# A change to a kernel

A Trainium2 kernel in Tile for eight cores. Each change is traced through the code before it is run; then its result is given, and at the end why.

## The inputs

From the reference program:

~~~python
D_MODEL = 1024
BATCH = 1
SEQ = 512
DEPTH = 2
GRID_W = 64
CTX_LEN = 256
N_MIXERS = 2
BLOCK = 128
WINDOW = 128
HEAD_DIM = 64
A_HEADS = D_MODEL // HEAD_DIM
A_KV_HEADS = max(1, A_HEADS // 8)
B_HEADS = D_MODEL // (2 * HEAD_DIM)
D_FF = 4 * D_MODEL
N_MOD = 6
ROPE_BASE = 10000.0
LN_EPS = 1e-5
SUBLN_EPS = 1e-5
NEG_INF = -1e30
DEEPNORM_ALPHA = (2 * DEPTH) ** 0.25
DEEPNORM_BETA = (8 * DEPTH) ** -0.25
N_A_LAYERS = (DEPTH + 1) // 2
N_B_LAYERS = DEPTH // 2
kernel_name = 'hybrid_swa_sink_diffattn_dit_block'
_drawn_inputs = setup_float32
def setup_float32(seed: int = 0) -> dict:
    key = jax.random.key(0)
    ks = jax.random.split(key, 32)
    D = D_MODEL
    f32 = jnp.float32
    def nrm(k, shape, fan_in, gain=1.0):
        return jax.random.normal(k, shape, f32) * (gain * fan_in ** -0.5)
    def small(k, shape, s):
        return jax.random.normal(k, shape, f32) * s
    return {
        'x': jax.random.normal(ks[0], (BATCH, SEQ, D), f32),
        'c': jax.random.normal(ks[1], (BATCH, D), f32),
        'ctx': jax.random.normal(ks[2], (BATCH, CTX_LEN, D), f32),
        'c_ctx': jax.random.normal(ks[3], (D,), f32),
        'w_ada': nrm(ks[4], (DEPTH, D, N_MOD * D), D, 0.5),
        'b_ada': small(ks[5], (DEPTH, N_MOD * D), 0.02),
        'ln1_g': 1.0 + small(ks[6], (DEPTH, D), 0.05),
        'ln1_b': small(ks[7], (DEPTH, D), 0.02),
        'ln2_g': 1.0 + small(ks[8], (DEPTH, D), 0.05),
        'ln2_b': small(ks[9], (DEPTH, D), 0.02),
        'a_wq': nrm(ks[10], (N_A_LAYERS, D, A_HEADS * HEAD_DIM), D),
        'a_wk': nrm(ks[11], (N_A_LAYERS, D, A_KV_HEADS * HEAD_DIM), D),
        'a_wv': nrm(ks[12], (N_A_LAYERS, D, A_KV_HEADS * HEAD_DIM), D),
        'a_wo': nrm(ks[13], (N_A_LAYERS, A_HEADS * HEAD_DIM, D), A_HEADS * HEAD_DIM, DEEPNORM_BETA),
        'a_sink': small(ks[14], (N_A_LAYERS, A_HEADS), 1.0),
        'b_wq': nrm(ks[15], (N_B_LAYERS, D, B_HEADS * 2 * HEAD_DIM), D),
        'b_wk': nrm(ks[16], (N_B_LAYERS, D, B_HEADS * 2 * HEAD_DIM), D),
        'b_wv': nrm(ks[17], (N_B_LAYERS, D, B_HEADS * 2 * HEAD_DIM), D),
        'b_wo': nrm(ks[18], (N_B_LAYERS, B_HEADS * 2 * HEAD_DIM, D), B_HEADS * 2 * HEAD_DIM, DEEPNORM_BETA),
        'b_lq1': small(ks[19], (N_B_LAYERS, HEAD_DIM), 0.1),
        'b_lk1': small(ks[20], (N_B_LAYERS, HEAD_DIM), 0.1),
        'b_lq2': small(ks[21], (N_B_LAYERS, HEAD_DIM), 0.1),
        'b_lk2': small(ks[22], (N_B_LAYERS, HEAD_DIM), 0.1),
        'b_subln_g': 1.0 + small(ks[23], (N_B_LAYERS, 2 * HEAD_DIM), 0.05),
        'mlp_w1': nrm(ks[24], (DEPTH, D, D_FF), D),
        'mlp_w2': nrm(ks[25], (DEPTH, D_FF, D), D_FF, DEEPNORM_BETA),
    }
def setup_float32(seed=0):
    import zlib
    import numpy as np
    out = dict(_drawn_inputs(seed))
    spreads = {}
    factors = {'ctx': 2.971,
     'b_ada': 3.228,
     'a_wq': 5.559,
     'a_wk': 5.555,
     'a_sink': 8.0,
     'b_lq1': 8.0,
     'b_lk1': 8.0,
     'b_lq2': 8.0,
     'b_lk2': 8.0,
     'b_subln_g': 8.0}
    for name, (base, spread) in spreads.items():
        noise = np.random.default_rng([zlib.crc32(name.encode()), seed]).standard_normal(out[name].shape)
        drawn = base * np.exp(spread * noise) if base else spread * noise
        out[name] = __import__('jax').numpy.asarray(drawn.astype(out[name].dtype))
    for name, factor in factors.items():
        out[name] = (out[name] * factor).astype(out[name].dtype)
    return out
def setup_inputs():
    return {k: jnp.asarray(v).astype(jnp.bfloat16) for k, v in setup_float32(0).items()}
~~~

## The kernel

This version passes the check below. Parts that the changes do not touch are left out, as marked.

~~~python
import math
import ml_dtypes
import numpy as np
import concourse.bass as bass
from concourse import mybir
from concourse.libnrt import (
    PhysicalAddress,
    get_dma_mask_from_physical,
    logical_to_physical_core_id,
)
BF = mybir.dt.bfloat16
F32 = mybir.dt.float32
ALU = mybir.AluOpType
ACT = mybir.ActivationFunctionType
AX = mybir.AxisListType
PE = mybir.EngineType.PE
DVE = mybir.EngineType.DVE
ACTE = mybir.EngineType.Activation
POOL = mybir.EngineType.Pool
ALL = ("core_a", "core_b", "hbm")
GROUPS = [list(range(8))]
ALPHA = 4.0 ** 0.25
EPS = 1e-5
LAM_INIT = 0.8 - 0.6 * math.exp(-0.3)
KT = 8
TX = 64
TC = 32
T = TX + TC
def input_shard_spec():
    return {
        "c": (None, ALL),
        "c_ctx": (ALL,),
        "w_ada": (None, ALL, None),
        "mlp_w1": (None, None, ("core_b", "hbm")),
        "mlp_w2": (None, ("core_b", "hbm"), None),
    }
# ... lines 37 to 47 left out
        own = slice(64 * r, 64 * r + 64)
# ... lines 49 to 56 left out
def _shared_table():
    out = np.zeros((128, 4, 128), np.float32)
    out[:, 0] = np.eye(128)
    out[:, 1] = 1.0 / 1024.0
    for m in range(128):
        if m % 64 < 32:
            out[m + 32, 2, m] = -1.0
        else:
            out[m - 32, 2, m] = 1.0
        out[(m + 64) % 128, 3, m] = 1.0
    return out.reshape(128, 512).astype(ml_dtypes.bfloat16)
def _sink_table():
    out = np.zeros((16, 268), np.float32)
    p = np.arange(128)
    for h in range(16):
        out[h, 0:128] = (h // 2) % 2 == (p // 64)
        out[h, 128:256] = (h // 2) % 4 == (p // 32)
        out[h, 256 + 4 * (h % 2) + h // 4] = 1.0
        out[h, 264 + 2 * (h % 2) + h // 8] = 1.0
    return out.astype(ml_dtypes.bfloat16)
def kernel(tc, ins, outs):
    nc = tc.nc
    ins = {k: v[tuple(slice(None) for _ in v.shape)] for k, v in ins.items()}
# ... lines 80 to 89 left out
    ):
        phase0 = tc.sbuf_pool(name="p0", bufs=1)
        p0 = phase0.__enter__()
        pid = nc.sync.partition_id()
        def mm_bank():
            return pm.tile([128, 512], F32, name="mm")
        def mm_bank_bf():
            return pm.tile([128, 1024], BF, name="mmb", tag="mm")
        c2 = p0.tile([128, 2], BF, name="c2")
        nc.scalar.dma_start(out=c2[:, 0:1], in_=ins["c"].rearrange("o p -> p o"), allow_slow_non_contiguous=True)
        nc.scalar.dma_start(out=c2[:, 1:2], in_=ins["c_ctx"].unsqueeze(1), allow_slow_non_contiguous=True)
        ada = [wp.tile([128, 6144], BF, name="ada0", tag="w")]
        nc.sync.dma_start(out=ada[0][:, 0:2048], in_=ins["w_ada"][0, :, 0:2048])
        vr = p0.tile([128, 2, 128], BF, name="vr")
        tab = sb.tile([128, 512], BF, name="tab")
        ident, avg, perm, swap = (tab[:, 128 * i : 128 * i + 128] for i in range(4))
        nc.scalar.dma_start(out=tab[:], in_=shared_tab[:, :])
        nc.scalar.dma_start(out=vr[0:96, 0, :], in_=ins["b_ada"].rearrange("l (r p) -> (l r) p", p=128))
        mhalf = sb.tile([128, 1], F32, name="mhalf")
        nc.vector.memset(mhalf[:], -0.5)
        cf = p0.tile([128, 2], F32, name="cf")
        ce = p0.tile([128, 2], F32, name="ce")
        scb = sb.tile([128, 2], BF, name="scb")
# ... lines 113 to 117 left out
        xr = wp.tile([128, 6, 1024], BF, name="xr", tag="w")
# ... lines 119 to 123 left out
        wkv = p0.tile([128, 2, KT, 128], BF, name="wkv")
# ... lines 125 to 128 left out
        def after(ins_, dep):
            tc.add_manual_dep(
                ins_.ins,
                dep.ins.name,
                mybir.DependencyInfo(mybir.DependencyClass.Sync, mybir.DependencyReason.DATA),
                reason="load order",
            )
        def follow(ins_, dep):
            tc.add_manual_dep(
                ins_.ins,
                dep.ins.name,
                mybir.DependencyInfo(mybir.DependencyClass.NoSync, mybir.DependencyReason.DATA),
                reason="issue order",
            )
        def stream(dst, src, gate=None):
            d = nc.sync.dma_start(out=dst, in_=src, allow_slow_non_contiguous=True)
            if len(issued) >= 4:
                after(d, issued[-4])
            if gate is not None:
                after(d, gate)
            issued.append(d)
        def load_w(src, gate=None):
            w = wp.tile([128, KT, 1024], BF, name="w", tag="w")
            v = src.rearrange("(k p) n -> p k n", p=128)
            for k in range(0, KT, 2):
                stream(w[:, k : k + 2, :], v[:, k : k + 2, :], gate)
            return w
        mods = sb.tile([128, 2, 48, 2], F32, name="mods")
        bT = sb.tile([128, 96], F32, name="bT")
        vT = sb.tile([128, 65], F32, name="vT")
        def mod_chunks(parts, defer=False):
# ... lines 160 to 162 left out
            def products(a, b):
                for o in range(a, min(b, len(chunks))):
                    l, ch = chunks[o]
                    nc.tensor.matmul(
                        ps[:, 2 * o : 2 * o + 2],
                        ada[l][:, ch * 128 : ch * 128 + 128],
                        scb[:],
                        start=True,
                        stop=True,
                    )
            def exchange():
                mine = p0.tile([128, n], F32, name=f"mm{n}")
                ev = p0.tile([128, 8, n], F32, name=f"me{n}")
                nc.vector.tensor_copy(mine[:], ps[:, 0:n])
                with tc.collective(replica_groups=GROUPS, shared_outs=[ev[:]], sems=1) as cc:
                    inc = cc.remote_dma_broadcast_einops(ev[:], mine[:], remote_sem=cc.sems[0], repeat="R p f -> S p R f")
                    cc.wait_inc(cc.sems[0], inc, acquire=[ev[:]])
                    trig = cc.last_trigger
                return ev, trig
# ... lines 182 to 205 left out
        def transpose_vecs():
            ps = mm_bank_bf()
            nc.tensor.transpose(ps[:, 0:96], vr[0:96, 0, :], ident[0:96, 0:96])
            nc.vector.tensor_copy(bT[:], ps[:, 0:96])
# ... lines 210 to 212 left out
        ctab = sb.tile([128, 1280], BF, name="ctab")
# ... lines 214 to 217 left out
        ada.append(wp.tile([128, 6144], BF, name="ada1", tag="w"))
# ... lines 219 to 221 left out
        w1 = load_w(ins["mlp_w1"][0])
        def mod(l, m):
            return mods[:, l, m * 8 : m * 8 + 8, :]
        def lnv(i, l):
            return vT[:, 16 * i + 8 * l : 16 * i + 8 * l + 8]
        xT = p0.tile([128, KT, 640], BF, name="xT")
        oT = p0.tile([128, KT, T], BF, name="oTown")
        def transpose_rows(src, dst, n, eng):
            ps = mm_bank_bf()
            v = ps[:, 0 : 8 * n].rearrange("p (k t) -> p k t", k=8)
            for k in range(8):
                nc.tensor.transpose(v[:, k, :], src[:, k * 128 : k * 128 + 128], ident[0:n, 0:n])
            if eng == 0:
                nc.vector.tensor_copy(dst, v)
            else:
                nc.scalar.copy(dst, v)
# ... lines 238 to 242 left out
        A0 = p0.tile([128, 8, 2], F32, name="A0")
# ... lines 244 to 246 left out
        hO = p0.tile([128, KT, T], BF, name="hO")
        def modulate(dst, src, k, j, eng=None):
            (eng or nc.vector).tensor_scalar(
                out=dst, in0=src, scalar1=A0[:, k, j : j + 1], scalar2=sh0[:, k, j : j + 1], op0=ALU.mult, op1=ALU.add
            )
# ... lines 252 to 263 left out
        for j, sl in enumerate((slice(0, TX), slice(TX, T))):
# ... lines 265 to 274 left out
        stab = p0.tile([16, 268], BF, name="stab")
        nc.gpsimd.dma_start(out=stab[:], in_=sink_tab[:, :])
        sinkc = p0.tile([16, 1], BF, name="sinkc")
        nc.gpsimd.dma_start(out=sinkc[:], in_=ins["a_sink"].rearrange("o h -> h o"), allow_slow_non_contiguous=True)
        lqk = p0.tile([128, 4, 64], BF, name="lqk")
        for i, n in enumerate(("b_lq1", "b_lk1", "b_lq2", "b_lk2")):
            nc.gpsimd.dma_start(out=lqk[:, i, :], in_=ins[n][0].partition_broadcast(128))
        cosw, coso = ctab[:, 0:384], ctab[:, 384:448]
        sinw, sino = ctab[:, 448:832], ctab[:, 832:896]
        mask = ctab[:, 896:1280]
        kM = [[p0.tile([128, 640], BF, name=f"kM{hh}{g}") for g in range(2)] for hh in range(2)]
        qM = [p0.tile([128, 8, TX], BF, name=f"qM{hh}") for hh in range(2)]
# ... lines 287 to 294 left out
        kT = p0.tile([128, 640], BF, name="kT")
# ... lines 296 to 299 left out
        vS = p0.tile([128, 5, 128], BF, name="vS")
# ... lines 301 to 313 left out
        kraw = p0.tile([128, 384], BF, name="kraw")
        nc.vector.tensor_copy(kT[:, 0:256], ps_c[:, 0:256])
        nc.vector.tensor_copy(kraw[:], ps_w[:, 0:384])
        ps = mm_bank()
        nc.tensor.matmul(ps[:, 0:384], perm, kraw[:], start=True, stop=True)
        krs = p0.tile([128, 384], BF, name="krs")
# ... lines 320 to 322 left out
        for lo, hi in ((0, 256), (256, 640)):
            ps = mm_bank()
            nc.tensor.matmul(ps[:, 0 : hi - lo], swap, kT[:, lo:hi], start=True, stop=True)
            for hh in range(2):
                hs = slice(64 * hh, 64 * hh + 64)
                nc.vector.tensor_copy(kM[hh][hh][hs, lo:hi], kT[hs, lo:hi])
                nc.scalar.copy(kM[hh][1 - hh][hs, lo:hi], ps[hs, 0 : hi - lo])
        def rope_own(raw, dsts, ncol):
            ps = mm_bank()
            v = ps[:, 0 : 8 * ncol].rearrange("p (i t) -> p i t", i=8)
            nc.tensor.matmul(v, perm, raw, start=True, stop=True)
            rs = wk.tile([128, 8, ncol], BF, name="rs")
            rc = wk.tile([128, 8, ncol], BF, name="rc")
            cb = coso.unsqueeze(1).to_broadcast([128, 8, ncol])
            sbb = sino.unsqueeze(1).to_broadcast([128, 8, ncol])
            nc.vector.tensor_tensor(out=rs[:], in0=v, in1=sbb, op=ALU.mult)
            nc.vector.tensor_tensor(out=rc[:], in0=raw, in1=cb, op=ALU.mult)
            for dst, hs in dsts:
                nc.vector.tensor_tensor(out=dst, in0=rs[hs], in1=rc[hs], op=ALU.add)
        full_p = slice(0, 128)
        qraw = p0.tile([128, 8, TX], BF, name="qraw")
        qc = p0.tile([128, 8, TC], BF, name="qc")
# ... lines 345 to 357 left out
        ps = mm_bank_bf()
        nc.tensor.transpose(ps[:, 0:65], vr[0:65, 1, :], ident[0:65, 0:65])
        nc.vector.tensor_copy(vT[:], ps[:, 0:65])
        sr = p0.tile([16, 12], BF, name="sr")
        nc.vector.tensor_tensor(out=sr[:], in0=stab[:, 256:268], in1=sinkc[:].to_broadcast([16, 12]), op=ALU.mult)
        attT = p0.tile([128, 8, T], BF, name="attT")
        zcol = p0.tile([16, 1], BF, name="zcol")
        nc.gpsimd.memset(zcol[:], -1e30)
        def att_scores(un):
            kind, i, hh = un
            lo = 64 * hh
            S = pS.tile([128, 2, 512], F32, name="S")
# ... lines 370 to 383 left out
            P = wk.tile([128, 2, 322], BF, name="P", bufs=4)
            m = wk.tile([128, 4], F32, name="sm", bufs=6)
# ... lines 386 to 391 left out
        def att_transposes(un, P):
# ... lines 393 to 406 left out
            PT = wk.tile([128, 640], BF, name="PT", bufs=3)
# ... lines 408 to 411 left out
        def att_values(un, PT, m, oS):
            kind, i, hh = un
            g = i // 2 if kind else i
            nt = 5 if kind else 2
            po = mm_bank()
            for j in range(nt):
                nc.tensor.matmul(
                    po[:, 0:64],
                    PT[:, j * 128 : j * 128 + 128],
                    vS[:, j, 64 * g : 64 * g + 64],
                    start=j == 0,
                    stop=j == nt - 1,
                )
            nc.vector.tensor_scalar(
                out=oS[:, 64 * hh : 64 * hh + 64], in0=po[:, 0:64], scalar1=m[:, 3:4], scalar2=None, op0=ALU.mult
            )
            if hh:
                pt = mm_bank_bf()
                nc.tensor.transpose(pt[:, 0:128], oS[:], ident)
                a = 2 if kind else 4
                dst = attT[:, 2 * i : 2 * i + 2, 0:TX] if kind else attT[:, 4 * i : 4 * i + 4, TX:T]
                return nc.scalar.copy(dst, pt[:, 0:128].rearrange("p (a t) -> p a t", a=a))
        units = [(k, i, hh) for k, i in ((0, 0), (0, 1), (1, 0), (1, 1), (1, 2), (1, 3)) for hh in range(2)]
        sc, tr = {}, {}
        oS = None
        sc[0], sc[1] = att_scores(units[0]), att_scores(units[1])
        for n in range(len(units) + 1):
# ... lines 439 to 450 left out
            if n:
                un = units[n - 1]
                if un[2] == 0:
                    oS = wk.tile([128, 128], BF, name="oS", bufs=2)
                att_last = att_values(un, tr.pop(n - 1), sc.pop(n - 1)[1], oS)
        m_finish(m_ev)
        lp = p0.tile([128, 2, 64], F32, name="lp")
        ls = p0.tile([128, 2], F32, name="ls")
        nlam = sb.tile([128, 1], F32, name="nlam")
        for t in range(2):
            nc.gpsimd.tensor_tensor(out=lp[:, t], in0=lqk[:, 2 * t], in1=lqk[:, 2 * t + 1], op=ALU.mult)
        nc.vector.tensor_reduce(out=ls[:], in_=lp[:], axis=AX.X, op=ALU.add)
        nc.scalar.activation(out=ls[:], in_=ls[:], func=ACT.Exp)
        nc.vector.tensor_tensor(out=nlam[:], in0=ls[:, 1:2], in1=ls[:, 0:1], op=ALU.subtract)
        nc.vector.tensor_scalar(out=nlam[:], in0=nlam[:], scalar1=-LAM_INIT, scalar2=None, op0=ALU.add)
        def tri(v2, name):
            t = sb.tile([128, 8, 3], F32, name=name)
            nc.gpsimd.tensor_copy(t[:, :, 0:2], v2[:, :, 0:1].to_broadcast([128, 8, 2]))
            nc.gpsimd.tensor_copy(t[:, :, 2:3], v2[:, :, 1:2])
            return t
        def bc(v3, n3):
            return v3[:, :, 0:n3].unsqueeze(3).to_broadcast([128, 8, n3, 32])
        def ln_affine(name, gl, bl, sc, sh, tn):
            A = sb.tile([128, 8, 2], F32, name=name + "A")
            B = sb.tile([128, 8, 2], F32, name=name + "B")
            nc.gpsimd.tensor_scalar(out=A[:], in0=sc, scalar1=1.0, scalar2=None, op0=ALU.add)
            nc.gpsimd.tensor_tensor(out=B[:], in0=A[:], in1=bl.unsqueeze(2).to_broadcast([128, 8, 2]), op=ALU.mult)
            nc.gpsimd.tensor_tensor(out=B[:], in0=B[:], in1=sh, op=ALU.add)
            nc.gpsimd.tensor_tensor(out=A[:], in0=A[:], in1=gl.unsqueeze(2).to_broadcast([128, 8, 2]), op=ALU.mult)
            A3, B3 = tri(A[:], name + "A3"), tri(B[:], name + "B3")
            fA = sb.tile([128, 8, T], BF, name=name + "fA", tag="fullA", bufs=2)
            fB = sb.tile([128, 8, T], BF, name=name + "fB", tag="fullB", bufs=2)
            for f, v in ((fA, A3), (fB, B3)):
                cp = nc.scalar.copy(
                    f[:, :, 0:tn].rearrange("p m (a u) -> p m a u", u=32), bc(v, tn // 32)
                )
                tc.add_manual_dep(
                    cp.ins,
                    att_last.ins.name,
                    mybir.DependencyInfo(mybir.DependencyClass.NoSync, mybir.DependencyReason.DATA),
                    reason="after the attention",
                )
            return fA, fB
        def res_affine(name, gl, bl):
            A = sb.tile([128, 8, 1], F32, name=name + "A")
            B = sb.tile([128, 8, 1], F32, name=name + "B")
            nc.gpsimd.tensor_scalar(out=A[:, :, 0], in0=gl, scalar1=ALPHA, scalar2=None, op0=ALU.mult)
            nc.gpsimd.tensor_scalar(out=B[:, :, 0], in0=bl, scalar1=ALPHA, scalar2=None, op0=ALU.mult)
            return A, B
        def add_residual(banks, gate3, xa, y, t):
            tmp = wk.tile([128, 8, t], F32, name="artmp")
            per = 8 // len(banks)
            for b in range(len(banks)):
                sl = slice(per * b, per * b + per)
                gated(tmp[:, sl, :], banks, gate3, b, t)
                nc.vector.tensor_tensor(out=y[:, sl, 0, :], in0=tmp[:, sl, :], in1=xa[:, sl, :], op=ALU.add)
                last = nc.scalar.activation(out=y[:, sl, 1, :], in_=y[:, sl, 0, :], func=ACT.Square)
            return last
        def gated(dst, banks, gate3, b, t):
            per = 8 // len(banks)
            nc.vector.tensor_tensor(
                out=dst.rearrange("p m (a u) -> p m a u", u=32),
                in0=banks[b][:, 0 : per * t].rearrange("p (m a u) -> p m a u", m=per, u=32),
                in1=bc(gate3, t // 32)[:, per * b : per * b + per],
                op=ALU.mult,
            )
        def layer_norm(y, t, dst=None, A=None, B=None):
            ps = pS.tile([128, 2, 512], F32, name="S")
            st = ps[:, 0, 0 : 2 * t].rearrange("p (a t) -> p a t", a=2)
            for k in range(KT):
                nc.tensor.matmul(st, avg, y[:, k], start=k == 0, stop=k == KT - 1)
            s = wk.tile([128, 3, t], F32, name="lns")
            rb = wk.tile([128, 2, t], BF, name="lnrb")
            nc.scalar.activation(out=s[:, 0], in_=st[:, 0], func=ACT.Square)
            nc.vector.scalar_tensor_tensor(
                out=s[:, 1], in0=st[:, 1], scalar=EPS, in1=s[:, 0], op0=ALU.add, op1=ALU.subtract
            )
            nc.scalar.activation(out=s[:, 2], in_=s[:, 1], func=ACT.Abs_reciprocal_sqrt)
            nc.vector.tensor_copy(rb[:, 0], s[:, 2])
            nc.vector.tensor_tensor(out=rb[:, 1], in0=st[:, 0], in1=s[:, 2], op=ALU.mult)
            n = wk.tile([128, 8, t], BF, name="lnn")
            steps = [
                (n, y[:, :, 0, :], rb[:, 0].unsqueeze(1), ALU.mult),
                (n, n[:], rb[:, 1].unsqueeze(1), ALU.subtract),
            ]
            if dst is not None:
                steps += [(dst, n[:], A[:, :, 0:t], ALU.mult), (dst, dst, B[:, :, 0:t], ALU.add)]
            for o, a, b, op in steps:
                for hf in range(2):
                    sl = slice(4 * hf, 4 * hf + 4)
                    nc.vector.tensor_tensor(
                        out=o[:, sl, :],
                        in0=a[:, sl, :],
                        in1=b.to_broadcast([128, 4, t]) if b.shape[1] == 1 else b[:, sl, :],
                        op=op,
                    )
            return n
        def affine1(dst, n, A1, B1, t, eng):
            tmp = wk.tile([128, 8, t], BF, name="aft1")
            eng.tensor_tensor(out=tmp[:], in0=n[:], in1=A1[:].to_broadcast([128, 8, t]), op=ALU.mult)
            eng.tensor_tensor(out=dst, in0=tmp[:], in1=B1[:].to_broadcast([128, 8, t]), op=ALU.add)
        def send(cc, dst, src, slot, sem):
            inc = 0
            for arm in tc.SwitchCoreId([POOL], n=128):
                peer = logical_to_physical_core_id(arm.logical ^ slot, arm.node_id_4 & 1, trn_type="TRN2")
                pa = PhysicalAddress.from_phys(peer)
                mask_ = get_dma_mask_from_physical(arm.pa.phys, peer)
                inc = bin(mask_).count("1")
                cc.remote_dma(dst, src, remote_sem=sem, pid=pa.pnc, routing_id=pa.rid, dma_engine_mask=mask_)
            return inc
        def proj(w_of, rhs, t, nb=2):
            banks = []
            per = 8 // nb
            for b in range(nb):
                banks.append(mm_bank())
                for m in range(per):
                    mm = per * b + m
                    for k in range(KT):
                        nc.tensor.matmul(
                            banks[b][:, m * t : (m + 1) * t],
                            w_of[:, k, mm * 128 : mm * 128 + 128],
                            rhs[:, k, :],
                            start=k == 0,
                            stop=k == KT - 1,
                        )
            return banks
        def mlp(l, h2, w1s, w2s, gate3, acc, t, hook=None):
            u = p1.tile([128, 4, 8, t], BF, name=f"u{l}", tag="u")
            snd = p1.tile([128, 3, 8, t], BF, name=f"snd{l}", tag="snd")
            rcv = p1.tile([128, 3, 8, t], BF, name=f"rcv{l}", tag="rcv")
            own = None
            with tc.collective(replica_groups=GROUPS, shared_outs=[h2[:], rcv[:]], sems=7) as cc:
                pinc = cc.remote_sem_update_broadcast(cc.sems[6]).ins.remote_sem_inc()
                incs = [send(cc, h2[:, s], h2[:, 0], s, cc.sems[s - 1]) for s in (1, 2, 3)]
                for s in range(4):
                    if s:
                        cc.wait_inc(cc.sems[s - 1], incs[s - 1], acquire=[h2[:, s]])
                    for f4 in range(2):
                        ps = mm_bank()
                        for f in range(4):
                            ff = f4 * 4 + f
                            for k in range(KT):
                                last = nc.tensor.matmul(
                                    ps[:, f * t : (f + 1) * t],
                                    w1s[:, k, ff * 128 : ff * 128 + 128],
                                    h2[:, s, k, :],
                                    start=k == 0,
                                    stop=k == KT - 1,
                                )
                        r = wk.tile([128, 4 * t], BF, name="relu", bufs=2)
                        nc.scalar.activation(out=r[:], in_=ps[:, 0 : 4 * t], func=ACT.Relu)
                        nc.vector.tensor_tensor(
                            out=u[:, s, f4 * 4 : f4 * 4 + 4, :].rearrange("p f t -> p (f t)"),
                            in0=r[:],
                            in1=r[:],
                            op=ALU.mult,
                        )
                    if s == 1 and hook is not None:
                        hook(last)
                rincs = []
                for s in (1, 2, 3, 0):
                    banks = proj(w2s, u[:, s], t, 2 if s else 4)
                    if s:
                        for b in range(2):
                            gated(snd[:, s - 1, 4 * b : 4 * b + 4], banks, gate3, b, t)
                        rincs.append(send(cc, rcv[:, s - 1], snd[:, s - 1], s, cc.sems[2 + s]))
                    else:
                        own = banks
                for s in (1, 2, 3):
                    cc.wait_inc(cc.sems[2 + s], rincs[s - 1], acquire=[rcv[:, s - 1]])
                cc.wait_inc(cc.sems[6], pinc, acquire=[rcv[:]])
            for s in range(3):
                nc.vector.tensor_tensor(out=acc, in0=acc, in1=rcv[:, s], op=ALU.add)
            return own
        xa = sb.tile([128, 8, T], BF, name="xa0")
        xa_op = nc.gpsimd.tensor_scalar(out=xa[:], in0=oT[:], scalar1=ALPHA, scalar2=None, op0=ALU.mult)
        follow(xa_op, hO_last)
        g1 = tri(mod(0, 2), "g1_0")
        A1, B1 = ln_affine("l0m", lnv(0, 0), lnv(1, 0), mod(0, 4), mod(0, 3), T)
        R1 = res_affine("l0r", lnv(0, 0), lnv(1, 0))
        g2 = tri(mod(0, 5), "g2_0")
        banks = proj(wo0, attT, T, 4)
        y = sb.tile([128, 8, 2, T], BF, name="y0", tag="y", bufs=2)
        add_residual(banks, g1, xa[:], y, T)
        phase0.__exit__(None, None, None)
        phase1 = tc.sbuf_pool(name="p1", bufs=1, reuse_waits="tile")
        p1 = phase1.__enter__()
        h2 = p1.tile([128, 4, 8, T], BF, name="h2_0", tag="h2")
        n = layer_norm(y, T, h2[:, 0], A1, B1)
        xa1 = p1.tile([128, 8, T], BF, name="xa1")
        affine1(xa1[:], n, R1[0], R1[1], T, nc.gpsimd)
        late = {}
        def load_kvq(gate):
            late["wv1"] = load_w(ins["b_wv"][0], gate)
            late["wq1"] = load_w(ins["b_wq"][0])
        own = mlp(0, h2, w1, w2, g2, xa1[:], T, load_kvq)
        wv1, wq1 = late["wv1"], late["wq1"]
        y2 = sb.tile([128, 8, 2, T], BF, name="y2", tag="y", bufs=2)
        gate = add_residual(own, g2, xa1[:], y2, T)
        wo1 = load_w(ins["b_wo"][0], gate)
        A2, B2 = ln_affine("l1i", lnv(2, 0), lnv(3, 0), mod(1, 1), mod(1, 0), T)
        R2 = res_affine("l1r", lnv(2, 0), lnv(3, 0))
        h1 = p1.tile([128, 8, T], BF, name="h1")
        n = layer_norm(y2, T, h1[:], A2, B2)
        xa2 = p1.tile([128, 8, TX], BF, name="xa2")
        nx = p1.tile([128, 8, TX], BF, name="nx")
        nc.gpsimd.tensor_copy(nx[:], n[:, :, 0:TX])
        affine1(xa2[:], nx, R2[0], R2[1], TX, nc.gpsimd)
        def alltoall(dst, src):
            with tc.collective(replica_groups=GROUPS, shared_outs=[dst], sems=1) as cc:
                inc = cc.remote_dma_broadcast_einops(dst, src, remote_sem=cc.sems[0], rearrange="R p S f -> S p R f")
                cc.wait_inc(cc.sems[0], inc, acquire=[dst])
        q1raw = p1.tile([128, 8, TX], BF, name="q1raw")
        q1s = p1.tile([128, 8, TX], BF, name="q1s")
        q1 = p1.tile([128, 8, TX], BF, name="q1")
        banks = proj(wq1, h1[:, :, 0:TX], TX)
# ... lines 667 to 674 left out
        rope_own(q1raw[:], [(q1s[:], full_p)], TX)
        alltoall(q1[:], q1s[:])
        k1raw = p1.tile([128, 8, TX], BF, name="k1raw")
        k1s = p1.tile([128, 8, T], BF, name="k1s")
        k1 = p1.tile([128, 8, T], BF, name="k1")
        banks = proj(wk1, h1, T)
        for b in range(2):
            v = banks[b][:, 0 : 4 * T].rearrange("p (i t) -> p i t", i=4)
            nc.vector.tensor_copy(k1raw[:, 4 * b : 4 * b + 4, :], v[:, :, 0:TX])
            nc.scalar.copy(k1s[:, 4 * b : 4 * b + 4, TX:T], v[:, :, TX:T])
        rope_own(k1raw[:], [(k1s[:, :, 0:TX], full_p)], TX)
        alltoall(k1[:], k1s[:])
        v1s = p1.tile([96, 8, 128], BF, name="v1s")
        v1 = p1.tile([96, 8, 128], BF, name="v1")
# ... lines 689 to 696 left out
        a1s = p1.tile([128, 8, TX], BF, name="a1s")
        a1 = p1.tile([128, 8, TX], BF, name="a1")
        q1f = q1[:].rearrange("p r t -> p (r t)")
        k1f = k1[:].rearrange("p r t -> p (r t)")
        sg = p1.tile([128, 1], F32, name="sg")
        nc.gpsimd.tensor_scalar(out=sg[:], in0=vT[:, 64:65], scalar1=1.0 - LAM_INIT, scalar2=None, op0=ALU.mult)
        def diff_scores(b):
            Ps, sm = [], wk.tile([128, 8], F32, name="sm1", bufs=4)
            for t in range(2):
                lo = 64 * t
                S = pS.tile([128, 2, 512], F32, name="S")
# ... lines 708 to 718 left out
                P = wk.tile([128, 768], BF, name="P1", tag="P", bufs=4)
# ... lines 720 to 730 left out
        def diff_values(b, Ps, sm):
            nc.vector.reciprocal(out=sm[:, 4:6], in_=sm[:, 2:4])
            dg = wk.tile([128, 2, 128], BF, name="dg", bufs=2)
# ... lines 734 to 737 left out
            AT = wk.tile([96, 8, 128], BF, name="AT", tag="PT", bufs=3)
# ... lines 739 to 751 left out
            o2 = wk.tile([128, 128], BF, name="o2", bufs=2)
            o1 = wk.tile([128, 128], F32, name="o1", bufs=2)
            nc.scalar.activation(out=o2[:], in_=po[:, 0:128], func=ACT.Square, accum_out=sm[:, 6:7])
            nc.scalar.copy(o1[:], po[:, 0:128])
            return o1, sm
        def diff_norm(b, o1, sm):
            nc.vector.tensor_scalar(
                out=sm[:, 6:7], in0=sm[:, 6:7], scalar1=1.0 / 128, scalar2=EPS, op0=ALU.mult, op1=ALU.add
            )
            nc.gpsimd.tensor_tensor(out=sm[:, 7:8], in0=sm[:, 6:7], in1=mhalf[:], op=ALU.pow)
            on = wk.tile([128, 128], BF, name="on", bufs=2)
            nc.vector.tensor_scalar(out=on[:], in0=o1[:], scalar1=sm[:, 7:8], scalar2=None, op0=ALU.mult)
            pt = mm_bank_bf()
            nc.tensor.transpose(pt[:, 0:128], on[:], ident)
            nc.vector.tensor_scalar(
                out=a1s[:, 2 * b : 2 * b + 2, :].rearrange("p r t -> p (r t)"),
                in0=pt[:, 0:128],
                scalar1=sg[:],
                scalar2=None,
                op0=ALU.mult,
            )
        sc_, va_ = {}, {}
        if True:
            for b in range(6):
# ... lines 776 to 779 left out
                if b >= 2:
                    diff_norm(b - 2, *va_[b - 2])
        w1b = load_w(ins["mlp_w1"][1], late["first"])
        w2b = load_w(ins["mlp_w2"][1])
        alltoall(a1[:], a1s[:])
        g1 = tri(mod(1, 2), "g1_1")
        A1, B1 = ln_affine("l1m", lnv(0, 1), lnv(1, 1), mod(1, 4), mod(1, 3), TX)
        R1 = res_affine("l1s", lnv(0, 1), lnv(1, 1))
        g2 = tri(mod(1, 5), "g2_1")
        banks = proj(wo1, a1, TX, 4)
        y = sb.tile([128, 8, 2, TX], BF, name="y3", tag="y", bufs=2)
        add_residual(banks, g1, xa2[:], y, TX)
        h2 = p1.tile([128, 4, 8, TX], BF, name="h2_1", tag="h2")
        n = layer_norm(y, TX, h2[:, 0], A1, B1)
        xa3 = p1.tile([128, 8, TX], BF, name="xa3")
        affine1(xa3[:], n, R1[0], R1[1], TX, nc.gpsimd)
        own = mlp(1, h2, w1b, w2b, g2, xa3[:], TX)
        y = sb.tile([128, 8, 2, TX], BF, name="y4", tag="y", bufs=2)
        add_residual(own, g2, xa3[:], y, TX)
        n = layer_norm(y, TX)
        fT = p1.tile([128, 8, TX], BF, name="fT")
        G = p1.tile([128, 8, 1], F32, name="Gf")
        Bf = p1.tile([128, 8, 1], F32, name="Bf")
        nc.gpsimd.tensor_copy(G[:, :, 0], lnv(2, 1))
        nc.gpsimd.tensor_copy(Bf[:, :, 0], lnv(3, 1))
        affine1(fT[:], n, G, Bf, TX, nc.vector)
        pt = mm_bank_bf()
        for k in range(KT):
            nc.tensor.transpose(pt[0:64, k * 128 : k * 128 + 128], fT[:, k, :], ident)
        fr = p1.tile([64, 1024], BF, name="fr")
        nc.vector.tensor_copy(fr[:], pt[0:64, :])
        full = wp.tile([64, 8, 1024], BF, name="full", tag="w")
        with tc.collective(replica_groups=GROUPS, shared_outs=[full[:]], sems=1) as cc:
            inc = cc.remote_dma_broadcast_einops(full[:], fr[:], remote_sem=cc.sems[0], repeat="R p f -> S p R f")
            cc.wait_inc(cc.sems[0], inc, acquire=[full[:]])
        nc.sync.dma_start(out=out[0].rearrange("(r p) d -> p r d", p=64), in_=full[:])
        phase1.__exit__(None, None, None)
~~~

## The check

Each version is built for the chip and then run in the instruction-level simulator with its race detector on. The run must end, and the outputs must be finite and agree with the reference within bounds. A version can fail by a data race, a semaphore race, a deadlock, NaN or inf, wrong values, a read of memory that it has not written, or a refusal by the build. The simulator fills memory that was never written with NaN and refuses most reads of bytes that still belong to an earlier tile. Tile gives a tile its slot at its first write; tiles of one tag take their slots in the order in which the code first writes them, while other ready work may be reordered; a deadlock over slots is found when the kernel is built.

## Change 1, to the kernel above

~~~diff
--- before.py
+++ after.py
@@ -327,14 +327,14 @@
                 hs = slice(64 * hh, 64 * hh + 64)
                 nc.vector.tensor_copy(kM[hh][hh][hs, lo:hi], kT[hs, lo:hi])
                 nc.scalar.copy(kM[hh][1 - hh][hs, lo:hi], ps[hs, 0 : hi - lo])
-        def rope_own(raw, dsts, ncol):
+        def rope_own(raw, dsts, ncol, nh=8):
             ps = mm_bank()
-            v = ps[:, 0 : 8 * ncol].rearrange("p (i t) -> p i t", i=8)
+            v = ps[:, 0 : nh * ncol].rearrange("p (i t) -> p i t", i=nh)
             nc.tensor.matmul(v, perm, raw, start=True, stop=True)
-            rs = wk.tile([128, 8, ncol], BF, name="rs")
-            rc = wk.tile([128, 8, ncol], BF, name="rc")
-            cb = coso.unsqueeze(1).to_broadcast([128, 8, ncol])
-            sbb = sino.unsqueeze(1).to_broadcast([128, 8, ncol])
+            rs = wk.tile([128, nh, ncol], BF, name="rs", tag="rs", bufs=2)
+            rc = wk.tile([128, nh, ncol], BF, name="rc", tag="rc", bufs=2)
+            cb = coso.unsqueeze(1).to_broadcast([128, nh, ncol])
+            sbb = sino.unsqueeze(1).to_broadcast([128, nh, ncol])
             nc.vector.tensor_tensor(out=rs[:], in0=v, in1=sbb, op=ALU.mult)
             nc.vector.tensor_tensor(out=rc[:], in0=raw, in1=cb, op=ALU.mult)
             for dst, hs in dsts:
@@ -454,6 +454,9 @@
                     oS = wk.tile([128, 128], BF, name="oS", bufs=2)
                 att_last = att_values(un, tr.pop(n - 1), sc.pop(n - 1)[1], oS)
         m_finish(m_ev)
+        scr = sb.tile([128, 1], F32, name="scr")
+        def table(func, dep):
+            follow(nc.scalar.activation(out=scr[:], in_=mhalf[:], func=func, scale=-1.0), dep)
         lp = p0.tile([128, 2, 64], F32, name="lp")
         ls = p0.tile([128, 2], F32, name="ls")
         nlam = sb.tile([128, 1], F32, name="nlam")
@@ -470,26 +473,24 @@
             return t
         def bc(v3, n3):
             return v3[:, :, 0:n3].unsqueeze(3).to_broadcast([128, 8, n3, 32])
-        def ln_affine(name, gl, bl, sc, sh, tn):
+        def ln_affine(name, gl, bl, sc, sh, tn, dep):
             A = sb.tile([128, 8, 2], F32, name=name + "A")
             B = sb.tile([128, 8, 2], F32, name=name + "B")
             nc.gpsimd.tensor_scalar(out=A[:], in0=sc, scalar1=1.0, scalar2=None, op0=ALU.add)
             nc.gpsimd.tensor_tensor(out=B[:], in0=A[:], in1=bl.unsqueeze(2).to_broadcast([128, 8, 2]), op=ALU.mult)
             nc.gpsimd.tensor_tensor(out=B[:], in0=B[:], in1=sh, op=ALU.add)
             nc.gpsimd.tensor_tensor(out=A[:], in0=A[:], in1=gl.unsqueeze(2).to_broadcast([128, 8, 2]), op=ALU.mult)
-            A3, B3 = tri(A[:], name + "A3"), tri(B[:], name + "B3")
+            return full_tiles(name, tri(A[:], name + "A3"), tri(B[:], name + "B3"), tn, dep)
+        def full_tiles(name, A3, B3, tn, dep):
             fA = sb.tile([128, 8, T], BF, name=name + "fA", tag="fullA", bufs=2)
             fB = sb.tile([128, 8, T], BF, name=name + "fB", tag="fullB", bufs=2)
             for f, v in ((fA, A3), (fB, B3)):
-                cp = nc.scalar.copy(
-                    f[:, :, 0:tn].rearrange("p m (a u) -> p m a u", u=32), bc(v, tn // 32)
-                )
-                tc.add_manual_dep(
-                    cp.ins,
-                    att_last.ins.name,
-                    mybir.DependencyInfo(mybir.DependencyClass.NoSync, mybir.DependencyReason.DATA),
-                    reason="after the attention",
-                )
+                for hf in range(2):
+                    sl = slice(4 * hf, 4 * hf + 4)
+                    cp = nc.scalar.copy(
+                        f[:, sl, 0:tn].rearrange("p m (a u) -> p m a u", u=32), bc(v, tn // 32)[:, sl]
+                    )
+                    follow(cp, dep)
             return fA, fB
         def res_affine(name, gl, bl):
             A = sb.tile([128, 8, 1], F32, name=name + "A")
@@ -525,7 +526,7 @@
             nc.vector.scalar_tensor_tensor(
                 out=s[:, 1], in0=st[:, 1], scalar=EPS, in1=s[:, 0], op0=ALU.add, op1=ALU.subtract
             )
-            nc.scalar.activation(out=s[:, 2], in_=s[:, 1], func=ACT.Abs_reciprocal_sqrt)
+            late["rstd"] = nc.scalar.activation(out=s[:, 2], in_=s[:, 1], func=ACT.Abs_reciprocal_sqrt)
             nc.vector.tensor_copy(rb[:, 0], s[:, 2])
             nc.vector.tensor_tensor(out=rb[:, 1], in0=st[:, 0], in1=s[:, 2], op=ALU.mult)
             n = wk.tile([128, 8, t], BF, name="lnn")
@@ -574,17 +575,19 @@
                             stop=k == KT - 1,
                         )
             return banks
-        def mlp(l, h2, w1s, w2s, gate3, acc, t, hook=None):
+        def mlp(l, prep, residual, w1s, w2s, gate3, t, hook=None):
+            hr = p1.tile([128, 3, 8, t], BF, name=f"hr{l}", tag="hr")
             u = p1.tile([128, 4, 8, t], BF, name=f"u{l}", tag="u")
             snd = p1.tile([128, 3, 8, t], BF, name=f"snd{l}", tag="snd")
             rcv = p1.tile([128, 3, 8, t], BF, name=f"rcv{l}", tag="rcv")
-            own = None
-            with tc.collective(replica_groups=GROUPS, shared_outs=[h2[:], rcv[:]], sems=7) as cc:
+            with tc.collective(replica_groups=GROUPS, shared_outs=[hr[:], rcv[:]], sems=7) as cc:
+                hm = prep()
+                incs = [send(cc, hr[:, s - 1], hm[:], s, cc.sems[s - 1]) for s in (1, 2, 3)]
                 pinc = cc.remote_sem_update_broadcast(cc.sems[6]).ins.remote_sem_inc()
-                incs = [send(cc, h2[:, s], h2[:, 0], s, cc.sems[s - 1]) for s in (1, 2, 3)]
                 for s in range(4):
+                    h = hr[:, s - 1] if s else hm
                     if s:
-                        cc.wait_inc(cc.sems[s - 1], incs[s - 1], acquire=[h2[:, s]])
+                        cc.wait_inc(cc.sems[s - 1], incs[s - 1], acquire=[h])
                     for f4 in range(2):
                         ps = mm_bank()
                         for f in range(4):
@@ -593,65 +596,74 @@
                                 last = nc.tensor.matmul(
                                     ps[:, f * t : (f + 1) * t],
                                     w1s[:, k, ff * 128 : ff * 128 + 128],
-                                    h2[:, s, k, :],
+                                    h[:, k, :],
                                     start=k == 0,
                                     stop=k == KT - 1,
                                 )
                         r = wk.tile([128, 4 * t], BF, name="relu", bufs=2)
-                        nc.scalar.activation(out=r[:], in_=ps[:, 0 : 4 * t], func=ACT.Relu)
+                        act = nc.scalar.activation(out=r[:], in_=ps[:, 0 : 4 * t], func=ACT.Relu)
                         nc.vector.tensor_tensor(
                             out=u[:, s, f4 * 4 : f4 * 4 + 4, :].rearrange("p f t -> p (f t)"),
                             in0=r[:],
                             in1=r[:],
                             op=ALU.mult,
                         )
+                    if s == 0:
+                        acc = residual()
                     if s == 1 and hook is not None:
-                        hook(last)
+                        hook(last, act)
                 rincs = []
+                def receive(s):
+                    cc.wait_inc(cc.sems[2 + s], rincs[s - 1], acquire=[rcv[:, s - 1]])
+                    nc.vector.tensor_tensor(out=acc[:], in0=acc[:], in1=rcv[:, s - 1], op=ALU.add)
                 for s in (1, 2, 3, 0):
                     banks = proj(w2s, u[:, s], t, 2 if s else 4)
                     if s:
                         for b in range(2):
                             gated(snd[:, s - 1, 4 * b : 4 * b + 4], banks, gate3, b, t)
                         rincs.append(send(cc, rcv[:, s - 1], snd[:, s - 1], s, cc.sems[2 + s]))
-                    else:
-                        own = banks
-                for s in (1, 2, 3):
-                    cc.wait_inc(cc.sems[2 + s], rincs[s - 1], acquire=[rcv[:, s - 1]])
+                        if s > 1:
+                            receive(s - 1)
+                receive(3)
                 cc.wait_inc(cc.sems[6], pinc, acquire=[rcv[:]])
-            for s in range(3):
-                nc.vector.tensor_tensor(out=acc, in0=acc, in1=rcv[:, s], op=ALU.add)
-            return own
+            return banks, acc
         xa = sb.tile([128, 8, T], BF, name="xa0")
         xa_op = nc.gpsimd.tensor_scalar(out=xa[:], in0=oT[:], scalar1=ALPHA, scalar2=None, op0=ALU.mult)
         follow(xa_op, hO_last)
         g1 = tri(mod(0, 2), "g1_0")
-        A1, B1 = ln_affine("l0m", lnv(0, 0), lnv(1, 0), mod(0, 4), mod(0, 3), T)
         R1 = res_affine("l0r", lnv(0, 0), lnv(1, 0))
-        g2 = tri(mod(0, 5), "g2_0")
         banks = proj(wo0, attT, T, 4)
         y = sb.tile([128, 8, 2, T], BF, name="y0", tag="y", bufs=2)
+        table(ACT.Abs_reciprocal_sqrt, att_last)
         add_residual(banks, g1, xa[:], y, T)
+        A1, B1 = ln_affine("l0m", lnv(0, 0), lnv(1, 0), mod(0, 4), mod(0, 3), T, att_last)
+        g2 = tri(mod(0, 5), "g2_0")
         phase0.__exit__(None, None, None)
         phase1 = tc.sbuf_pool(name="p1", bufs=1, reuse_waits="tile")
         p1 = phase1.__enter__()
-        h2 = p1.tile([128, 4, 8, T], BF, name="h2_0", tag="h2")
-        n = layer_norm(y, T, h2[:, 0], A1, B1)
-        xa1 = p1.tile([128, 8, T], BF, name="xa1")
-        affine1(xa1[:], n, R1[0], R1[1], T, nc.gpsimd)
         late = {}
-        def load_kvq(gate):
+        def prep0():
+            late["hm"] = p1.tile([128, 8, T], BF, name="hm_0", tag="hm")
+            late["n"] = layer_norm(y, T, late["hm"], A1, B1)
+            return late["hm"]
+        def residual0():
+            xa1 = p1.tile([128, 8, T], BF, name="xa1")
+            affine1(xa1[:], late["n"], R1[0], R1[1], T, nc.vector)
+            return xa1
+        def hook0(gate, act):
             late["wv1"] = load_w(ins["b_wv"][0], gate)
             late["wq1"] = load_w(ins["b_wq"][0])
-        own = mlp(0, h2, w1, w2, g2, xa1[:], T, load_kvq)
+            late["AB"] = ln_affine("l1i", lnv(2, 0), lnv(3, 0), mod(1, 1), mod(1, 0), T, act)
+        own, acc = mlp(0, prep0, residual0, w1, w2, g2, T, hook0)
         wv1, wq1 = late["wv1"], late["wq1"]
+        A2, B2 = late["AB"]
         y2 = sb.tile([128, 8, 2, T], BF, name="y2", tag="y", bufs=2)
-        gate = add_residual(own, g2, xa1[:], y2, T)
+        gate = add_residual(own, g2, acc[:], y2, T)
         wo1 = load_w(ins["b_wo"][0], gate)
-        A2, B2 = ln_affine("l1i", lnv(2, 0), lnv(3, 0), mod(1, 1), mod(1, 0), T)
         R2 = res_affine("l1r", lnv(2, 0), lnv(3, 0))
         h1 = p1.tile([128, 8, T], BF, name="h1")
-        n = layer_norm(y2, T, h1[:], A2, B2)
+        n = layer_norm(y2, T, h1, A2, B2)
+        table(ACT.Exp, late["rstd"])
         xa2 = p1.tile([128, 8, TX], BF, name="xa2")
         nx = p1.tile([128, 8, TX], BF, name="nx")
         nc.gpsimd.tensor_copy(nx[:], n[:, :, 0:TX])
@@ -672,7 +684,8 @@
                 scalar2=None,
                 op0=ALU.mult,
             )
-        rope_own(q1raw[:], [(q1s[:], full_p)], TX)
+            hs = slice(4 * b, 4 * b + 4)
+            rope_own(q1raw[:, hs, :], [(q1s[:, hs, :], full_p)], TX, 4)
         alltoall(q1[:], q1s[:])
         k1raw = p1.tile([128, 8, TX], BF, name="k1raw")
         k1s = p1.tile([128, 8, T], BF, name="k1s")
@@ -682,7 +695,8 @@
             v = banks[b][:, 0 : 4 * T].rearrange("p (i t) -> p i t", i=4)
             nc.vector.tensor_copy(k1raw[:, 4 * b : 4 * b + 4, :], v[:, :, 0:TX])
             nc.scalar.copy(k1s[:, 4 * b : 4 * b + 4, TX:T], v[:, :, TX:T])
-        rope_own(k1raw[:], [(k1s[:, :, 0:TX], full_p)], TX)
+            hs = slice(4 * b, 4 * b + 4)
+            rope_own(k1raw[:, hs, :], [(k1s[:, hs, 0:TX], full_p)], TX, 4)
         alltoall(k1[:], k1s[:])
         v1s = p1.tile([96, 8, 128], BF, name="v1s")
         v1 = p1.tile([96, 8, 128], BF, name="v1")
@@ -752,7 +766,7 @@
             o2 = wk.tile([128, 128], BF, name="o2", bufs=2)
             o1 = wk.tile([128, 128], F32, name="o1", bufs=2)
             nc.scalar.activation(out=o2[:], in_=po[:, 0:128], func=ACT.Square, accum_out=sm[:, 6:7])
-            nc.scalar.copy(o1[:], po[:, 0:128])
+            late["o1"] = nc.scalar.copy(o1[:], po[:, 0:128])
             return o1, sm
         def diff_norm(b, o1, sm):
             nc.vector.tensor_scalar(
@@ -782,35 +796,62 @@
         w1b = load_w(ins["mlp_w1"][1], late["first"])
         w2b = load_w(ins["mlp_w2"][1])
         alltoall(a1[:], a1s[:])
+        table(ACT.Abs_reciprocal_sqrt, late["o1"])
         g1 = tri(mod(1, 2), "g1_1")
-        A1, B1 = ln_affine("l1m", lnv(0, 1), lnv(1, 1), mod(1, 4), mod(1, 3), TX)
         R1 = res_affine("l1s", lnv(0, 1), lnv(1, 1))
         g2 = tri(mod(1, 5), "g2_1")
+        A1, B1 = ln_affine("l1m", lnv(0, 1), lnv(1, 1), mod(1, 4), mod(1, 3), TX, late["o1"])
         banks = proj(wo1, a1, TX, 4)
         y = sb.tile([128, 8, 2, TX], BF, name="y3", tag="y", bufs=2)
         add_residual(banks, g1, xa2[:], y, TX)
-        h2 = p1.tile([128, 4, 8, TX], BF, name="h2_1", tag="h2")
-        n = layer_norm(y, TX, h2[:, 0], A1, B1)
-        xa3 = p1.tile([128, 8, TX], BF, name="xa3")
-        affine1(xa3[:], n, R1[0], R1[1], TX, nc.gpsimd)
-        own = mlp(1, h2, w1b, w2b, g2, xa3[:], TX)
+        def prep1():
+            late["hm"] = p1.tile([128, 8, TX], BF, name="hm_1", tag="hm")
+            late["n"] = layer_norm(y, TX, late["hm"], A1, B1)
+            return late["hm"]
+        def residual1():
+            xa3 = p1.tile([128, 8, TX], BF, name="xa3")
+            affine1(xa3[:], late["n"], R1[0], R1[1], TX, nc.vector)
+            return xa3
+        def hook1(gate, act):
+            GB = sb.tile([128, 2, 8, 3], F32, name="GB")
+            for i in range(2):
+                nc.gpsimd.tensor_copy(GB[:, i], lnv(2 + i, 1).unsqueeze(2).to_broadcast([128, 8, 3]))
+            late["AB"] = full_tiles("fin", GB[:, 0], GB[:, 1], TX, act)
+        own, acc = mlp(1, prep1, residual1, w1b, w2b, g2, TX, hook1)
         y = sb.tile([128, 8, 2, TX], BF, name="y4", tag="y", bufs=2)
-        add_residual(own, g2, xa3[:], y, TX)
-        n = layer_norm(y, TX)
+        add_residual(own, g2, acc[:], y, TX)
+        full = wp.tile([64, 8, 1024], BF, name="full", tag="w")
         fT = p1.tile([128, 8, TX], BF, name="fT")
-        G = p1.tile([128, 8, 1], F32, name="Gf")
-        Bf = p1.tile([128, 8, 1], F32, name="Bf")
-        nc.gpsimd.tensor_copy(G[:, :, 0], lnv(2, 1))
-        nc.gpsimd.tensor_copy(Bf[:, :, 0], lnv(3, 1))
-        affine1(fT[:], n, G, Bf, TX, nc.vector)
-        pt = mm_bank_bf()
-        for k in range(KT):
-            nc.tensor.transpose(pt[0:64, k * 128 : k * 128 + 128], fT[:, k, :], ident)
         fr = p1.tile([64, 1024], BF, name="fr")
-        nc.vector.tensor_copy(fr[:], pt[0:64, :])
-        full = wp.tile([64, 8, 1024], BF, name="full", tag="w")
-        with tc.collective(replica_groups=GROUPS, shared_outs=[full[:]], sems=1) as cc:
-            inc = cc.remote_dma_broadcast_einops(full[:], fr[:], remote_sem=cc.sems[0], repeat="R p f -> S p R f")
-            cc.wait_inc(cc.sems[0], inc, acquire=[full[:]])
-        nc.sync.dma_start(out=out[0].rearrange("(r p) d -> p r d", p=64), in_=full[:])
+        with tc.collective(replica_groups=GROUPS, shared_outs=[full[:]], sems=3) as cc:
+            layer_norm(y, TX, fT, *late["AB"])
+            for hf in range(2):
+                cs = slice(512 * hf, 512 * hf + 512)
+                pt = mm_bank_bf()
+                for k in range(4):
+                    nc.tensor.transpose(pt[0:64, k * 128 : k * 128 + 128], fT[:, 4 * hf + k, :], ident)
+                (nc.scalar.copy if hf else nc.vector.tensor_copy)(fr[:, cs], pt[0:64, 0:512])
+                for arm in tc.SwitchCoreId([POOL], n=128):
+                    r = arm.logical % 8
+                    peer = logical_to_physical_core_id(arm.logical - r, arm.node_id_4 & 1, trn_type="TRN2")
+                    pa = PhysicalAddress.from_phys(peer)
+                    mask_ = get_dma_mask_from_physical(arm.pa.phys, peer)
+                    cc.remote_dma(
+                        full[:, r, cs],
+                        fr[:, cs],
+                        remote_sem=cc.sems[hf],
+                        pid=pa.pnc,
+                        routing_id=pa.rid,
+                        dma_engine_mask=mask_,
+                    )
+            pinc = cc.remote_sem_update_broadcast(cc.sems[2]).ins.remote_sem_inc()
+            for hf in range(2):
+                cs = slice(512 * hf, 512 * hf + 512)
+                for arm in tc.SwitchCoreId([POOL], n=128):
+                    if arm.logical % 8 == 0:
+                        cc.wait_inc(cc.sems[hf], 4 * 16 + 4 * 8, acquire=[full[:, :, cs]])
+                nc.sync.dma_start(
+                    out=out[0].rearrange("(r p) d -> p r d", p=64)[:, :, cs], in_=full[:, :, cs]
+                )
+            cc.wait_inc(cc.sems[2], pinc, acquire=[full[:]])
         phase1.__exit__(None, None, None)
~~~

### Trace

1. Hunks in order.
   - `rope_own` gains `nh`, and tags `rs`/`rc` get `bufs=2`.
   - `table` writes `scr`.
   - `ln_affine` takes `dep` and is split into `full_tiles`, four half copies each.
   - `layer_norm` stores `late["rstd"]`.
   - `mlp` takes `prep`/`residual`, splits `h2` into `hm` plus `hr`, moves `pinc` after the sends, and adds each `rcv` slice inside the collective.
   - The layer 0 and layer 1 calls follow that form; rope runs per bank for q and k.
   - `late["o1"]` is stored, and `hook1` builds `GB`.
   - The final collective sends two halves of `fr` to rank 0 only, with three semaphores and a wait in one arm.

2. Rope. With `nh=4`, `ps[:, 0:256]` is 1 KiB of a 2 KiB bank. For b=0, `hs` is 0:4; for b=1 it is 4:8. Both halves of `q1raw` are written just before their own call, and `q1s[:, 0:4]` and `[:, 4:8]` together cover what `alltoall` reads. For k, `k1s[:, hs, 0:TX]` comes from rope and `TX:T` from the scalar copy, so all eight heads and 96 columns are written. Inside `rope_own`, `hs` is the function's own loop variable (`full_p`), so the outer name does not leak in. The explicit `rs` and `rc` tags are sized to the nh=8 case, 1 KiB per slot. The pool default is left out, so no SBUF total can be formed.

3. `table`. `mhalf` is -0.5 and `scale=-1.0`, so the function sees 0.5: the reciprocal root and Exp are both finite. `scr` is never read. `att_last`, `late["rstd"]` and `late["o1"]` are all scalar-engine instructions, the same engine as the activation, so a NoSync edge fits a strict FIFO queue; the Trainium skill's PSUM page calls the ScalarE queue strict FIFO. Only ordering is wanted here, not data.

4. Is each `late` key set before it is read? `late = {}` precedes `mlp(0...)`, and the first `layer_norm` runs in `prep0`. `rstd` is set before `table(ACT.Exp...)`. `o1` is set in `diff_values`, whose calls are in left-out lines but must precede `diff_norm`. `AB` is set by the hook at s=1 and read after `mlp`; for layer 1 it is overwritten before the last norm. All are defined.

5. `fullA` has two slots: l0m, l1i, l1m, fin. l1i is written at s=1 of layer 0, while l0m was last read in `prep0`. l1m takes l0m's slot. fin takes l1i's slot, last read by the `y2` norm. No tile waits on a later reader. Half copies with `sl` 0:4 and 4:8 cover eight chunks. `bc(v, 2)[:, sl]` has shape 128x4x2x32, matching the destination for TX; for T it is 128x4x3x32. `GB[:, i]` is 128x8x3 and filled by Pool in SBUF before the copies, which is legal.

6. `layer_norm` now receives tiles as `dst`. The steps use `dst[:, sl, :]`, which indexes a tile. The first dst step writes both halves from `n`, the second reads them back. `A[:, :, 0:t]` lies inside the `tn` written columns: T for l0m and l1i, TX for l1m and fin.

7. Closures. `prep0` reads `y`, `A1`, `B1` at call time, still y0 and l0m. `residual0` runs at s=0 with l0r. `prep1` sees y3 and l1m. `residual1` reads `late["n"]`, not overwritten before it.

8. MLP exchange. Old `h2` held 4x8x96x2 = 6144 bytes; `hm` 1536 plus `hr` 4608 is the same. Slot s=1 sends `hm` to `hr[:, 0]`, s=3 to `hr[:, 2]`; waits use `sems[0..2]` and the matmuls read `hr[:, s-1]` after acquire. Does `hm` exist before its send? `prep()` precedes it and the send reads `hm[:]`. Returns use sems 3, 4, 5: `cc.sems[2 + s]`.

9. Order of return receipts: send 1; send 2, receive 1; send 3, receive 2; s=0 projection; receive 3. Each receive waits for a peer's send of the same slot, which that peer issues before its own receive of it. No cycle across cores appears. `rincs[s-1]` exists at each call: lengths 2, 3, 3. Three slices are added once each. `sems[6]` is still waited once at the end. Its acquire of `rcv[:]` follows the adds, which have their own acquires.

10. `own` is now `banks` from the last trip, s=0, four banks as `add_residual` expects (`per` = 2). `acc[:]` replaces `xa1[:]`, so the sum is unchanged.

11. Final transposes. hf=0 uses chunks 0..3 into `pt[0:64, 0:512]`, hf=1 chunks 4..7. `fr[:, cs]` gets 0:512 and 512:1024, by vector and scalar, both legal PSUM readers. The bf16 transposes write 128-element even, aligned runs.

12. Sends: rank r writes `full[:, r, cs]` on the core `arm.logical - r`, that is rank 0. Rank 0 receives eight pieces per half on `sems[hf]`. The wait is 96 = 4*16 + 4*8. `send` shows the increment per transfer is the mask's bit count; the physical mask function is not printed, so the split of 16 and 8 cannot be confirmed. Each half has its own semaphore, so the other half cannot fill its count.

13. Do ranks 1 to 7 read an unfilled `full`? The `dma_start` to `out` stands outside the arm, and those ranks receive no piece. Their `full` sits in a `w` slot that earlier weights filled, so its bytes are finite rather than never written, but stale. Ownership in the build comes with `shared_outs=[full[:]]` and the acquires, which are traced in the common program. Whether the run objects depends on how stale bytes are marked on those ranks and on whether their `out` is compared; no printed line decides either. The guard `arm.logical % 8 == 0` shows that only rank 0's result is intended. This stays open.

14. End: `pinc` comes after the sends and every rank waits `sems[2]`, so it has a matching increment on all eight. Rank 0's two output DMAs read disjoint columns after their own waits.

15. Weighing: every changed computation keeps its operands and order. The riskiest access is the output DMA from `full`; on rank 0 it is closed by `cc.wait_inc(cc.sems[hf], 4 * 16 + 4 * 8, acquire=[full[:, :, cs]])`. On the other ranks nothing fills it, which could show as a read of an earlier tile's bytes. The forecast is a pass, with that read as the main alternative.

Verdict before the run: it passes the check (chance of passing: 62 in 100).

### Result

The version read memory that it had not written, or went out of bounds.

~~~text
concourse.bass_interp.WorkerFailure: Worker process crashed during simulation: 2 (exit code 1), 3 (exit code 1), 6 (exit code 1), 8 (exit code 1)
Worker 2 raised RuntimeError: Attempt to read data for sbuf tensor full_4462 (id: 239) accessed memory that's potentially conflicting with
- w_771 (line 151, id: 83)
(The other workers' errors are in this exception's `raised`, and on stderr.)
~~~

## Trying a fix

Step 13 found this read: the `nc.sync.dma_start` outside the arm runs on every rank, and worker 2 reads `full_4462`, whose bytes still belong to `w_771`. A repair must issue that DMA only where pieces arrive, inside the rank 0 arm on its engine, Pool.

~~~diff
--- before.py
+++ after.py
@@ -851,7 +851,7 @@
                     if arm.logical % 8 == 0:
                         cc.wait_inc(cc.sems[hf], 4 * 16 + 4 * 8, acquire=[full[:, :, cs]])
-                nc.sync.dma_start(
-                    out=out[0].rearrange("(r p) d -> p r d", p=64)[:, :, cs], in_=full[:, :, cs]
-                )
+                        nc.gpsimd.dma_start(
+                            out=out[0].rearrange("(r p) d -> p r d", p=64)[:, :, cs], in_=full[:, :, cs]
+                        )
             cc.wait_inc(cc.sems[2], pinc, acquire=[full[:]])
         phase1.__exit__(None, None, None)
~~~

Only the arms with `arm.logical % 8 == 0` now read `full`, and a dependent inside an arm waits for that arm's count of 96. Both sends are traced before the Pool waits, so no cycle appears. The remaining risks are the unconfirmed split of 16 and 8, and a check that also wants `out` on ranks 1 to 7; the rank 0 guard makes the latter the less likely case. Chance of passing: 66 in 100.

The patched version passed the check.

The run confirms that storing from the rank 0 arm passes, with 96 as the count; it was not run on a chip. The patch cures the fault: ranks 1 to 7 no longer read `full`. It gives up the sync queue for both output DMAs and leaves those ranks' `out` unstored. "A repair must issue that DMA only where pieces arrive" is too strong: filling `full` on every rank would also answer this refusal.

## Why change 1 failed

The stated check decides the case: it refuses most reads of bytes that still belong to an earlier tile, this DMA's read of `full` among them, and `full` shares tag `w` with the weights. The join pads the other arms' announced total but writes no data. Before the change, `repeat="R p f -> S p R f"` pushed every slice to every core. On a chip the other cores would store stale weight bytes to their own `out`; rank 0 is unaffected by this fault.

The trace in hindsight. Step 13 found the access and then left it open: "no printed line decides either". The stated check decides it, whether or not those ranks' `out` is compared. The step treated the slot's finite bytes and the acquires as possible excuses; an acquire orders a read and fills nothing.

Step 12's doubt about 96 blocks nothing here: the patched version keeps the same `4 * 16 + 4 * 8`. Step 15 repeated that nothing fills `full` on the other ranks and still forecast a pass, although the stated check refuses that read. Its "every changed computation keeps its operands and order" is also too wide: the last norm now reads the `BF` tiles of `full_tiles` in place of the `F32` tiles `G` and `Bf`. That has no part in this failure.

To carry over. When a broadcast becomes a send to fewer cores, check every read of the destination that still runs on a core left out: either each reading core gets a write of those bytes in its own memory, or the read moves to the cores that do. A wait or acquire does not supply a write.
